# A change to a kernel

A Trainium2 kernel in raw Bass. Each change is traced through the code before it is run; then its result is given, and at the end why.

## The inputs

From the reference program:

~~~python
D_MODEL = 1024
BATCH = 1
SEQ = 256
DEPTH = 1
DEC_BATCH = 8
DEC_SEQ = 1
PAST_LEN = 2048
PAGE_SIZE = 128
SSM_D_INNER = 2 * D_MODEL
SSM_HEADDIM = 64
SSM_HEADS = SSM_D_INNER // SSM_HEADDIM
SSM_GROUPS = 4
SSM_STATE = 128
SSM_CONV = 4
SSM_CHUNK = 128
SSM_CONV_CH = SSM_D_INNER + 2 * SSM_GROUPS * SSM_STATE
ATT_HEADS = 16
ATT_KV_HEADS = 4
ATT_GROUP = ATT_HEADS // ATT_KV_HEADS
ATT_HEAD_DIM = D_MODEL // ATT_HEADS
ATT_Q_DIM = ATT_HEADS * ATT_HEAD_DIM
ATT_KV_DIM = ATT_KV_HEADS * ATT_HEAD_DIM
WINDOW = 128
ROPE_THETA = 10000.0
MEM_LEN = 256
MEM_HEADS = 4
MEM_HEAD_DIM = D_MODEL // MEM_HEADS
MEM_Q_DIM = MEM_HEADS * MEM_HEAD_DIM
MOE_GROUPS = 4
MOE_EXPERTS_PER_GROUP = 8
MOE_EXPERTS = MOE_GROUPS * MOE_EXPERTS_PER_GROUP
MOE_TOP_K = 2
MOE_D_FF = 256
N_BRANCHES = 3
EPS = 1e-6
OFF_Z = N_BRANCHES * D_MODEL
OFF_XBC = OFF_Z + SSM_D_INNER
OFF_DT = OFF_XBC + SSM_CONV_CH
OFF_Q = OFF_DT + SSM_HEADS
OFF_K = OFF_Q + ATT_Q_DIM
OFF_V = OFF_K + ATT_KV_DIM
~~~

The reference program's inputs, by name, type and shape:

~~~text
x_prompt: float32 [1, 256, 1024]
x_sample: float32 [8, 1, 1024]
state_conv: float32 [1, 8, 3, 3072]
state_ssm: float32 [1, 8, 32, 64, 128]
cache_swa_k: float32 [1, 8, 128, 4, 64]
cache_swa_v: float32 [1, 8, 128, 4, 64]
cache_mem_k: float32 [1, 8, 256, 4, 256]
cache_mem_v: float32 [1, 8, 256, 4, 256]
mem_prompt: float32 [1, 256, 1024]
norm1_g: float32 [1, 1024]
w_in: float32 [1, 1024, 10784]
ssm_conv_w: float32 [1, 4, 3072]
ssm_conv_b: float32 [1, 3072]
ssm_dt_bias: float32 [1, 32]
ssm_a_log: float32 [1, 32]
ssm_d: float32 [1, 32]
ssm_norm_g: float32 [1, 2048]
att_q_norm_g: float32 [1, 64]
att_k_norm_g: float32 [1, 64]
att_sink: float32 [1, 16]
mem_norm_g: float32 [1, 1024]
w_mem_kv: float32 [1, 1024, 2048]
mem_q_norm_g: float32 [1, 256]
mem_k_norm_g: float32 [1, 256]
w_br_ssm: float32 [1, 2048, 1024]
w_br_swa: float32 [1, 1024, 1024]
w_br_mem: float32 [1, 1024, 1024]
w_out: float32 [1, 1024, 1024]
norm2_g: float32 [1, 1024]
w_router_group: float32 [1, 1024, 4]
b_router_group: float32 [1, 4]
w_router_expert: float32 [1, 1024, 32]
b_router_expert: float32 [1, 32]
w_exp_gate: float32 [1, 32, 1024, 256]
w_exp_up: float32 [1, 32, 1024, 256]
w_exp_down: float32 [1, 32, 256, 1024]
~~~

## The kernel

This version passes the check below. Parts that the changes do not touch are left out, as marked.

~~~python
from contextlib import ExitStack
import numpy as np
import concourse.bass as bass
from concourse import mybir
P = 128
D_MODEL = 1024
SEQ = 256
BATCH_S = 8
PAST_LEN = 2048
T = SEQ + BATCH_S
KT = D_MODEL // P
D_INNER = 2048
HEADDIM = 64
SSM_HEADS = 32
# ... lines 15 to 21 left out
HD = 64
# ... lines 23 to 25 left out
MEM_D = 256
# ... lines 27 to 31 left out
EPS = 1e-6
# ... lines 33 to 39 left out
ROUTES = GROUPS + EXPERTS
W_IN_AT, _at = {}, 0
W_IN_COLS = []
for _name, _off, _n in (("xbc", OFF_XBC, 12), ("k", OFF_K, 1), ("v", OFF_V, 1), ("q", OFF_Q, 4), ("mq", OFF_MQ, 4),
# ... lines 44 to 78 left out
    at = 0
# ... lines 80 to 83 left out
_place(
# ... lines 85 to 97 left out
    ("S", 3072),
    ("tab", TAB_W), ("vec", VEC_W),
    ("DT", 3 * SSM_HEADS), ("DTA", 3 * SSM_HEADS), ("AC", 2 * SSM_HEADS), ("WE", 2 * SSM_HEADS),
# ... lines 101 to 105 left out
def build_program(nc, ins, outs):
    ctx = ExitStack()
    with ctx:
# ... lines 109 to 119 left out
        at_s, at_g, at_c, at_xd, at_x, at_z = (MAP[n][0] for n in ("S", "G", "C", "XD", "X", "Z"))
# ... lines 121 to 140 left out
        psum = [ctx.enter_context(nc.psum_tensor(f"bank{i}", [P, 512], F32)) for i in range(8)]
# ... lines 142 to 144 left out
        def sem(name):
            if name not in sems:
                sems[name] = ctx.enter_context(nc.semaphore(name))
                counts[name] = 0
            return sems[name]
        def at(name, a=0, b=None, rows=P):
            off, n = MAP[name]
            b = n if b is None else b
            if name in apart:
                return apart[name][0:rows, a:b]
            return M[0:rows, off + a:off + b]
        def tiles(name, w, a=0, b=None, rows=P):
            return at(name, a, b, rows).rearrange("p (j w) -> p j w", w=w)
# ... lines 158 to 166 left out
        def each(ap, n):
            return ap.unsqueeze(1).to_broadcast([ap.shape[0], n, ap.shape[1]])
        def done(eng, instruction, name):
            s = sem(name)
            counts[name] += 1
            instruction.then_inc(s, 1)
            eng.wait_ge(s, counts[name])
        HN, X, C, Z = tiles("HN", T), tiles("X", T), tiles("C", T), tiles("Z", T)
        Q, KD, MQ, G = tiles("Q", T), tiles("KD", T), tiles("MQ", T), tiles("G", T)
        MK, MV, VT = tiles("MK", MEM), tiles("MV", D_MODEL), tiles("VT", KV * HD)
        XD = tiles("XD", D_INNER)
        DT, DTA, AC, WE = (tiles(n, SSM_HEADS) for n in ("DT", "DTA", "AC", "WE"))
        BT = tiles("BT", 4 * STATE)
        RS, TQ = at("RS"), at("TQ")
        EX = at("EX").rearrange("p (a j b) -> p a j b", a=2, b=BATCH_S)
        XS = tiles("XS", BATCH_S)
        ident = tab("ident")
        ones = tab("ones")
        XT, XSQ = tiles("X", T, 0, 8 * T), tiles("X", T, 8 * T, 16 * T)
        MT, MSQ = tiles("G", MEM, 0, 2048), tiles("G", MEM, 2048, 4096)
        MN = tiles("HN", MEM, 0, KT * MEM)
# ... lines 188 to 191 left out
        def low_part(eng, low, x, high):
            return eng.tensor_tensor(low, x, high.bitcast(F32), ALU.subtract)
        Q_SPLIT, MQ_SPLIT = (by_tiles(q_high, T), by_tiles(q_low, T)), (by_tiles(mq_high, T), by_tiles(mq_low, T))
        Y_SPLIT, OUT_SPLIT = (by_tiles(y_high, T), by_tiles(y_low, T)), (by_tiles(out_high, T), by_tiles(out_low, T))
        RSM = tiles("G", MEM, 4096, 5120)
        NEWC = at("G", 0, 27 * CONV_T).rearrange("p (j k) -> p j k", k=27)
        HIST = at("G", 648, 648 + 24 * CONV_T).rearrange("p (j b k) -> p j b k", b=BATCH_S, k=3)
        CB = tiles("G", 3 * P, 1224, 2760)
        KSQ, QSQ = tiles("G", T, 2760, 3816), tiles("G", T, 3816, 5928)
        EXB = at("TQ", 0, 2 * XS_T * BATCH_S).rearrange("p (a j b) -> p a j b", a=2, b=BATCH_S)
        DAS = at("S", 416, 448, 8)
        SBC = at("X", 4096, 5120, 8)
        HS = [at("X", 2048 * i, 2048 * (i + 1)).rearrange("p (j n) -> p j n", n=STATE) for i in range(2)]
        T2 = at("S", 0, 2048)
        BB = [at("S", 2048, 3072), at("X", 4096, 5120)]
        AC_ROWS = at("S", 704, 704 + SEQ, SSM_HEADS)
        AB = [at("X", 1024 * i, 1024 * (i + 1)).rearrange("p (q t) -> p q t", t=SEQ) for i in range(4)]
        SMS, PTS = [at("XD", 0, 1024), at("G", 5280, 6304)], [at("XD", 1024, 2048), at("G", 4256, 5280)]
# ... lines 210 to 220 left out
        RTOK = at("S", 224, 228)
        RSLOT = [at("S", 230 + i, 231 + i) for i in range(2)]
        WR = at("S", 256, 256 + KT * ROUTES).rearrange("p (k n) -> p k n", n=ROUTES)
        COMB = at("S", 600, 600 + 3 * (EXPERTS + QUAD)).rearrange("p (t e) -> p t e", e=EXPERTS + QUAD)
        MASK = mask_r[:, :].bitcast(F32).rearrange("p (t e) -> p t e", e=EXPERTS)
        PLACE = at("S", 840, 840 + 3 * (EXPERTS + QUAD)).rearrange("p (t e) -> p t e", e=EXPERTS + QUAD)
        ONE, *ONEW = (x.rearrange("p (t j s) -> p t j s", t=3, s=SLOTS) for x in (
            one_r[:, :].bitcast(F32), at("S", 2000, 2384), at("S", 2680, 3064)))
        BACK = at("S", 2400, 2400 + T)
        SG, ACTV = at("S", 256, 512), at("S", 1100, 1356)
# ... lines 231 to 235 left out
        assert mk_at + 16 * T <= MAP["S"][0] + 160
# ... lines 237 to 244 left out
        assert late + 3 * PIECE <= MAP["S"][0] + 160 and MAP["DT"][0] + PIECE <= MAP["ST"][0]
# ... lines 246 to 278 left out
        for i in range(4):
            chunks.append((("mq", i), [(cols(w_in, W_IN_AT["mq"] + i), 0, CW)]))
# ... lines 281 to 301 left out
        def chunk(n):
            return tiles("W", CW, CHUNK * (n % WBUFS), CHUNK * (n % WBUFS + 1))
        split_number = {}
        for name, _ in chunks:
            for part in ((("kd", 0), name) if name == ("kd", 1) else (name,)):
                if part[0] in ("mem", "xbc", "kd", "q", "mq"):
# ... lines 308 to 361 left out
        HG = tiles("W", P, buffer_of[2], buffer_of[2] + 1024)
# ... lines 363 to 400 left out
        def wait_filled(eng, name):
            bank, n = place[name]
            eng.wait_ge(filled[bank], n + 1)
            return psum[bank]
# ... lines 405 to 422 left out
        def _(pe):
# ... lines 424 to 541 left out
            for i in range(4):
# ... lines 543 to 560 left out
                if i == 3:
# ... lines 562 to 566 left out
                    b = opened("acT", 7)
                    for half in range(2):
                        mm = pe.transpose(b[0:SSM_HEADS, P * half:P * (half + 1)], AC[:, half, :], ident)
                    full(mm, "acT")
            for i in range(4):
                for c in range(2):
                    split_tile(("mq", 2 * i + c), c, HN_SPLIT, T, ("mq", i))
            def ssd_y(u):
                pe.wait_ge(sem("decay_ready"), u + 1)
                D = tiles("S", 3 * P, 1536 * (u % 2), 1536 * (u % 2 + 1))
                b = opened(("y", u), 5)
                for q in range(4):
                    h = 4 * u + q
                    o = b[64 * (q % 2):64 * (q % 2) + 64, SEQ * (q // 2):SEQ * (q // 2 + 1)]
                    pe.matmul(o, XD[:, 0, HEADDIM * h:HEADDIM * (h + 1)], D[:, q, 0:SEQ], start=True, stop=False)
                    mm = pe.matmul(o[:, P:SEQ], XD[:, 1, HEADDIM * h:HEADDIM * (h + 1)], D[:, q, SEQ:3 * P],
# ... lines 583 to 704 left out
            def sample_swa_out():
# ... lines 706 to 708 left out
                for b_ in range(BATCH_S):
                    for g in range(KV):
                        mm = pe.matmul(psum[2][32 * g:32 * (g + 1), MEM_D:MEM_D + P], FOURS[:, g, b_, :],
                                       each(vc[:, b_, HD * g:HD * (g + 1)], 2),
# ... lines 713 to 796 left out
            def branch_half(bank, h, x, first, last, ready=None, ks=range(KT)):
                pe.wait_ge(sem("branch_low"), h + 1)
                high, low = branch_high(h), branch_raw(h, w_low)
                for k in ks:
                    if ready is not None:
                        pe.wait_ge(sem(ready), k + 1)
                    for i, (w, x_) in enumerate(((high, x[0]), (high, x[1]), (low, x[0]))):
                        mm = pe.matmul(bank[:, 0:T], w[:, k, :], x_[:, k, :],
                                       start=(first and k + i == 0), stop=(last and k == KT - 1 and i == 2))
# ... lines 806 to 830 left out
            def route(k):
# ... lines 832 to 834 left out
                def token_squares(k, last):
                    for t, rows in parts:
                        mm = pe.matmul(psum[5][0:rows, 64 * t + 40:64 * t + 42], X1SQ[:, k % 2, P * t:P * t + rows],
                                       ones[:, 0:2], start=False, stop=(last and t == 1))
# ... lines 839 to 916 left out
            def gather_samples(half):
                o, last = psum[4 + half], one_r[0:40, 2 * P:3 * P]
                if half == 0:
                    mm = pe.matmul(o[:, :], last, sample_rows(0, 4)[0:40, :], start=False, stop=True)
                else:
                    pe.matmul(o[:, 0:256], last, sample_rows(4, 2)[0:40, :], start=False, stop=False)
                    mm = pe.matmul(o[:, 256:512], last, sample_rows(6, 2)[0:40, :], start=False, stop=True)
# ... lines 924 to 1194 left out
                        for j in range(QUAD):
                            part_used(*used, j)
                            load_late(kind, q, j)
                else:
                    with sp.Fori(0, QUADS // 2 - 1) as it:
                        for b in range(2):
                            q = it * 2 + b + 2
                            next_pieces("gate", q, b)
                            next_pieces("up", q, b)
                            next_pieces("down", q - 1, 1 - b)
                    sp.wait_ge(sem("down_filled1"), (QUADS - 1) * rounds)
                    for j in range(QUAD):
                        load_late("down", QUADS - 1, j)
                for first, end in ((0, 4), (4, 6), (6, KT)):
                    sp.wait_ge(sem("tile_added"), 2 + KT * QUADS * rounds - (KT - end))
                    sp.dma_start(outs["yT"][:, first:end, :], X1[:, first:end, :]).then_inc(sem("y_out"), 16)
            by_rounds(sp, experts)
            sp.wait_ge(sem("y_out"), 48)
        @block.gpsimd
        def _(pool):
            pool.wait_ge(sem("mem_normed"), 2)
            pool.wait_ge(sem("mem_squared"), 1)
            pool.dma_start(HIST, ins["histT"]).then_inc(sem("hist_in"), 16)
            for i in range(4):
                for c in range(2):
                    wait_drained(pool, ("mv", i, c))
            pool.dma_start(outs["p_mem_v"], MV).then_inc(sem("p_mem_out"), 16)
            pool.wait_ge(sem("mk_ready"), 2)
            pool.dma_start(outs["p_mem_kT"], MK).then_inc(sem("p_mem_out"), 16)
            for t in range(3):
                wait_drained(pool, ("v", t))
            pool.dma_start(outs["p_swa_v"], VT[:, 1, :]).then_inc(sem("p_v_out"), 16)
            pool.dma_start(outs["s_swa_v"][0:1, :].rearrange("o (b n) -> (o b) n", b=BATCH_S), VT[0:BATCH_S, 2, :]
                           ).then_inc(sem("s_v_out"), 16)
            pool.dma_start(outs["s_swa_v"][1:P, :], ins["swa_v"][1:P, :]).then_inc(sem("s_v_out"), 16)
            pool.wait_ge(sem("new_conv"), 1)
            pool.dma_start(outs["newconvT"], NEWC).then_inc(sem("small_out"), 16)
            def load_state(b):
                if b >= 2:
                    pool.wait_ge(sem(f"s_ssm_out{b % 2}"), 16 * (b // 2))
                pool.dma_start(HS[b % 2], ins["state_ssm"][b].rearrange("(j p) n -> p j n", p=P)
# ... lines 1236 to 1242 stand in the diff
            def load_bc(b):
                pool.dma_start(BB[b % 2], bc_rows[b:b + 1, :].to_broadcast([P, 1024])).then_inc(sem(f"bb_in{b % 2}"), 16)
            wait_drained(pool, "acT")
            pool.dma_start(ac_rows[0:1, :].rearrange("o (h t) -> (o h) t", t=SEQ), AC_ROWS
                           ).then_inc(sem("ac_rows_out"), 16)
            pool.wait_ge(sem("conv_active"), 3)
            pool.wait_ge(sem("new_conv"), 1)
            pool.wait_ge(sem("ac_rows_out"), 16)
            for u in range(8):
                load_segments(u)
# ... lines 1253 to 1261 stand in the diff
            pool.wait_ge(sem("qk_ready"), 12)
            pool.dma_start(outs["p_swa_kT"], KD[0:64, :, P:SEQ]).then_inc(sem("small_out"), 16)
            for g in range(4):
                wait_drained(pool, ("state", g))
            load_bc(0)
            pool.dma_start(outs["p_ssm"].rearrange("(j p) n -> p j n", p=P),
                           at("S", 0, 2048).rearrange("p (j n) -> p j n", n=STATE)).then_inc(sem("p_ssm_out"), 16)
            def store_state(b):
                pool.wait_ge(sem("state_new"), b + 1)
                pool.dma_start(outs["s_ssm"][b].rearrange("(j p) n -> p j n", p=P), HS[b % 2]
                               ).then_inc(sem(f"s_ssm_out{b % 2}"), 16)
            for b in range(BATCH_S):
                store_state(b)
                if b + 2 < BATCH_S:
                    pool.wait_ge(sem("sample_y"), b + 1)
                    load_bc(b + 2)
                    load_state(b + 2)
                if b == 2:
                    for part in range(2):
                        pool.wait_ge(sem("new_key"), part + 1)
                        pool.dma_start(outs["s_swa_kT"][part], RING[part][0:64, :]).then_inc(sem(f"s_k_out{part}"), 16)
            pool.wait_ge(sem("samples_done"), 1)
            pool.dma_start(WR, ins["w_router"].rearrange("(k p) n -> p k n", p=P)).then_inc(sem("router_in"), 16)
            for name, n in (("p_mem_out", 32), ("p_v_out", 16), ("small_out", 32), ("p_ssm_out", 16),
                            ("s_ssm_out0", 64), ("s_ssm_out1", 64), ("s_k_out0", 16), ("s_k_out1", 16), ("s_v_out", 32)):
                pool.wait_ge(sem(name), n)
        @block.scalar
        def _(act):
            a = nc.scalar
            def evac(name, dst, n, rows=P, src=None):
                b = wait_filled(act, name)
                drains(a.activation(dst, b[0:rows, 0:n] if src is None else src(b), ACT.Copy), name)
            def rstd(name, dst, width, n, preload=False):
                b = wait_filled(act, name)
                if preload:
                    a.preload_act_table_set("natural_log_exp_and_others")
                drains(a.activation(dst, b[:, 0:n], ACT.Ln, scale=1.0 / width, bias=EPS), name)
                wait_drained(act, name)
                done(act, a.activation(dst, dst, ACT.Exp, scale=-0.5), "rstd")
            halves_made = [0]
            def highs(end):
# ... lines 1303 to 1329 left out
            for i in range(4):
                for mt in range(2):
                    b = wait_filled(act, ("mv", i, mt))
                    drains(a.activation(MV[:, mt, CW * i:CW * (i + 1)], b[:, 0:CW], ACT.Copy,
                                        scale=at("ST", 62 + mt, 63 + mt)), ("mv", i, mt))
# ... lines 1335 to 1341 left out
            E1, U1, L1 = (at("S", 96 * i, 96 * (i + 1)) for i in range(1, 4))
            act.wait_ge(sem("dt_zeroed"), 1)
            b = wait_filled(act, "dt")
            a.activation(at("S", 0, 64), b[:, 0:64], ACT.Copy)
            drains(a.activation(at("S", 64, 96, BATCH_S), b[0:BATCH_S, 64:96], ACT.Copy), "dt")
            for j in range(CONV_T):
                evac(("xbc", j), X[:, j, :], T)
                highs(16 + j + 4)
                if j == 1:
                    act.wait_ge(sem("dt_minus_abs"), 1)
                    done(act, a.activation(E1, E1, ACT.Exp), "dt_exp")
                if j == 3:
                    act.wait_ge(sem("dt_one_plus"), 1)
                    done(act, a.activation(L1, U1, ACT.Ln), "dt_ln")
                    a.activation(at("S", 384, 384 + 32), vec("a_log"), ACT.Exp).then_inc(sem("a_exp"), 1)
                if j == 6:
                    act.wait_ge(sem("dta"), 1)
                    a.activation(DAS, DTA[0:8, 2, :], ACT.Exp).then_inc(sem("da_exp"), 1)
                if j == 18:
                    silu_conv(0)
            for j in range(KV):
                evac(("kd", j), KD[:, j, :], T)
                highs(40 + j + 4)
            wait_drained(act, ("kd", 3))
            a.activation(KSQ, KD, ACT.Square).then_inc(sem("qk_squared"), 1)
            for t, rows in enumerate((P, P, BATCH_S)):
                evac(("v", t), VT[0:rows, t, :], CW, rows)
            for j in range(8):
                evac(("q", j), Q[:, j, :], T)
                highs(44 + j + 4)
                if j == 1:
                    silu_conv(1)
            wait_drained(act, ("q", 7))
            a.activation(QSQ, Q, ACT.Square).then_inc(sem("qk_squared"), 1)
            for j in range(8):
                evac(("mq", j), MQ[:, j, :], T)
                if j == 0:
                    evac("acT", AC_ROWS, SEQ, SSM_HEADS)
                highs(52 + j + 4)
                if j == 3:
                    silu_conv(2)
            a.preload_act_table_set("natural_log_exp_and_others")
            act.wait_ge(sem("to_end"), 1)
            a.activation(WE, WE, ACT.Exp).then_inc(sem("end_decay"), 1)
            def branch_rounded(h):
                n = number[BRANCH[h // 2]]
                act.wait_ge(chunk_in[n % WBUFS], chunk_value[n])
# ... lines 1389 to 1394 stand in the diff
                    g, blk = u // 2, u % 2
                    evac(("o", u), Q[:, 2 * g:2 * g + 2, P * blk:P * (blk + 1)], 256,
                         src=lambda b: b[:, 0:256].rearrange("p (j q) -> p j q", j=2))
                if 27 <= i < 31:
                    h = i - 27
                    evac(("mo", h), MQ[:, 2 * h:2 * h + 2, 0:SEQ], 512,
                         src=lambda b: b[:, :].rearrange("p (j q) -> p j q", j=2))
                if 14 <= i < 22:
                    u = i - 14
                    width, st = P * (u % 2 + 1), 40 * (u % 2)
                    act.wait_ge(sem("swa_max"), u + 1)
                    for k in range(4):
                        p = SMS[u % 2][:, 256 * k:256 * k + width]
                        a.activation(p, p, ACT.Exp, bias=at("ST", st + 4 + k, st + 5 + k),
                                     accum_out=at("ST", st + 8 + k, st + 9 + k))
                    a.activation(at("ST", st + 12, st + 16), at("ST", st + 12, st + 16), ACT.Exp).then_inc(sem("exps"), 1)
                if 24 <= i < 28:
                    h = i - 24
                    act.wait_ge(sem("mem_max"), h + 1)
                    b, p = wait_filled(act, ("ms", h)), SMS[h % 2]
                    st = 20 + 6 * (h % 2)
                    a.activation(p[:, 0:MEM], b[:, 0:MEM], ACT.Exp, bias=at("ST", st, st + 1), scale=MEM_D ** -0.5,
                                 accum_out=at("ST", st + 2, st + 3))
                    a.activation(p[:, MEM:2 * MEM], b[:, MEM:2 * MEM], ACT.Exp, bias=at("ST", st + 1, st + 2),
                                 scale=MEM_D ** -0.5, accum_out=at("ST", st + 3, st + 4)).then_inc(sem("exps"), 1)
                if i < 40:
                    evac(("zg", i), Z[:, i, :] if i < 16 else G[:, i - 16, :], T)
                if i == 4:
                    for half in range(2):
                        evac(("btok", half), BT[:, half, :], 512)
# ... lines 1425 to 1433 stand in the diff
                    rstd(("qk_ss", i), RS, HD, T)
                if i == 9:
                    wait_filled(act, ("qk_ss", 7))
                    wait_drained(act, ("mq", 7))
                    a.activation(QSQ, MQ, ACT.Square).then_inc(sem("mq_squared"), 1)
                if 10 <= i < 14:
                    if i == 10:
                        wait_filled(act, ("y", 7))
                    g = i - 10
                    evac(("state", g), at("S", 512 * g, 512 * (g + 1)), 512)
                if i in (12, 13):
                    for h in (2 * i - 24, 2 * i - 23):
                        if h == 0:
                            act.wait_ge(sem("qk_ready"), 12)
                        else:
                            act.wait_ge(sem("mq_scaled"), h + 1)
                        rstd(("ss_mq", h), RS, MEM_D, T)
                if 14 <= i < 38 and (i - 14) % 3 == 0:
                    b_ = (i - 14) // 3
                    act.wait_ge(sem(f"state_in{b_ % 2}"), 16 * (b_ // 2 + 1))
                    for j in range(XS_T):
                        h = HS[b_ % 2][:, j, :]
                        last = a.activation(h, h, ACT.Copy, scale=EX[:, 1, j, b_:b_ + 1])
                    last.then_inc(sem("state_decayed"), 1)
                if i == 28:
                    wait_drained(act, ("zg", 15))
                    a.activation(at("Z"), at("Z"), ACT.Silu).then_inc(sem("z_active"), 1)
                if i == 31:
                    act.wait_ge(sem("y_gated"), 1)
                    a.activation(Z[:, :, 0:SEQ], C[:, 0:XS_T, 0:SEQ], ACT.Square).then_inc(sem("y_squared"), 1)
                if i == 24:
                    act.wait_ge(sem("sample_max"), 1)
                    b = wait_filled(act, "s_scores")
                    a.activation(SSM[:, 0:MEM], b[:, 0:MEM], ACT.Exp, bias=at("ST", 32, 33),
                                 scale=MEM_D ** -0.5, accum_out=at("ST", 34, 35)).then_inc(sem("sexp0"), 1)
                    a.activation(SSM[:, MEM:MEM + P], b[:, MEM:MEM + P], ACT.Exp, bias=at("ST", 33, 34),
                                 scale=HD ** -0.5, accum_out=at("ST", 35, 36)).then_inc(sem("sexp1"), 1)
                    a.activation(at("ST", 36, 37), at("ST", 36, 37), ACT.Exp).then_inc(sem("sample_exps"), 1)
                if i == 37:
                    wait_filled(act, "spt")
                    evac("s_out", SSM, 384)
# ... lines 1475 to 1483 left out
                if i == 38:
# ... lines 1485 to 1489 left out
                    for hh in range(2):
# ... lines 1491 to 1493 left out
                        last = a.activation(dst, src, ACT.Copy)
                    drains(last, "s_back")
# ... lines 1496 to 1550 left out
            a.activation(RTOK[:, 0:2], b[:, 0:P].rearrange("p (t n) -> p t n", n=64)[:, :, 40], ACT.Ln,
                         scale=1.0 / D_MODEL, bias=EPS)
            done(act, a.activation(RTOK[0:BATCH_S, 2:3], b[0:BATCH_S, 168:169], ACT.Ln, scale=1.0 / D_MODEL, bias=EPS),
                 "rtok")
            done(act, a.activation(RTOK, RTOK, ACT.Exp, scale=-0.5), "rtok")
# ... lines 1556 to 1560 left out
            done(act, a.activation(at("S", 1100, 1112), at("S", 1100, 1112), ACT.Exp), "route_exp")
            done(act, a.activation(at("S", 1112, 1115), at("S", 1112, 1115), ACT.Exp), "route_exp")
# ... lines 1563 to 1569 left out
            def experts(rounds):
                def gate_silu(n, which):
# ... lines 1572 to 1574 left out
                    a.activation(SG, psum[0][:, 0:D_FF], ACT.Silu, scale=RSLOT[which]).then_inc(sem("silu"), 1)
# ... lines 1576 to 1593 left out
        def _(dve):
# ... lines 1595 to 1597 left out
            v.memset(at("S", 0, 96), 0.0).then_inc(sem("dt_zeroed"), 1)
            dve.wait_ge(sem("vectors_in"), 16)
            def normed(out, x, r, gain, n):
                for k in range(KT):
                    last = v.scalar_tensor_tensor(out[:, k, 0:n], x[:, k, 0:n], vec(gain, k, k + 1), r,
                                                  ALU.mult, ALU.mult)
                link(last)
            dve.wait_ge(sem("mem_in"), 16)
            for k in range(KT):
                last = v.tensor_scalar(MN[:, k, :], MT[:, k, :], vec("gmem", k, k + 1), None, ALU.mult)
            link(last)
# ... lines 1609 to 1639 left out
            def memory_keys():
                for h in range(MEM_H):
                    dve.wait_ge(sem("rstd"), 3 + h)
                    for dt in range(2):
                        t = MK[:, 2 * h + dt, :]
                        last = v.scalar_tensor_tensor(t, t, vec("gmk", dt, dt + 1), RSM[:, h, :], ALU.mult, ALU.mult)
                last.then_inc(sem("mk_ready"), 1)
# ... lines 1647 to 1649 left out
            def conv(batch, back):
                js = range(4 * batch, 4 * (batch + 1))
                if back == 0:
                    for j in js:
                        wait_drained(dve, ("xbc", j))
                        last = v.tensor_scalar(C[:, j, 0:SEQ], X[:, j, 0:SEQ], tap(j, 3), vec("conv_b", j, j + 1),
                                               ALU.mult, ALU.add)
                else:
                    dve.wait_ge(sem("conv_tap"), 4 * batch + back)
                    for j in js:
                        last = v.scalar_tensor_tensor(C[:, j, back:SEQ], X[:, j, 0:SEQ - back], tap(j, 3 - back),
                                                      C[:, j, back:SEQ], ALU.mult, ALU.add)
                last.then_inc(sem("conv_tap"), 1)
            def conv_samples(batch):
                js = range(8 * batch, 8 * (batch + 1))
                cs, xs_ = C[:, js[0]:js[-1] + 1, SEQ:T], X[:, js[0]:js[-1] + 1, SEQ:T]
                tmp = at("S", 512, 512 + 64).rearrange("p (j b) -> p j b", b=BATCH_S)
# ... lines 1667 to 1676 left out
            R0, E1, U1, L1 = (at("S", 96 * i, 96 * (i + 1)) for i in range(4))
            AEXP = at("S", 384, 416)
            R3 = R0.rearrange("p (t h) -> p t h", t=3)
            dve.wait_ge(sem("tables_in"), 16)
            for h in range(12, 60):
# ... lines 1682 to 1685 left out
                if h == 19:
                    wait_drained(dve, "dt")
                    link(v.tensor_tensor(R3, R3, each(vec("dt_bias"), 3), ALU.add))
                    link(v.tensor_scalar(E1, R0, -1.0, None, ALU.mult))
                    done(dve, v.tensor_tensor(E1, E1, R0, ALU.min), "dt_minus_abs")
                if h == 21:
                    dve.wait_ge(sem("dt_exp"), 1)
                    done(dve, v.tensor_scalar(U1, E1, 1.0, None, ALU.add), "dt_one_plus")
                    link(v.tensor_scalar(at("S", 448, 544), U1, -1.0, None, ALU.add))
                    link(v.tensor_scalar(at("S", 544, 640), at("S", 448, 544), 0.0, None, ALU.is_equal))
                    link(v.tensor_tensor(at("S", 448, 544), at("S", 448, 544), at("S", 544, 640), ALU.add))
                    link(v.reciprocal(at("S", 448, 544), at("S", 448, 544)))
                if h == 23:
                    dve.wait_ge(sem("dt_ln"), 1)
                    link(v.tensor_tensor(L1, L1, at("S", 544, 640), ALU.add))
                    link(v.tensor_tensor(L1, L1, E1, ALU.mult))
                    link(v.tensor_tensor(L1, L1, at("S", 448, 544), ALU.mult))
                    link(v.tensor_scalar(R0, R0, 0.0, None, ALU.max))
                    link(v.tensor_tensor(at("DT"), R0, L1, ALU.add))
                    dve.wait_ge(sem("a_exp"), 1)
                    link(v.tensor_tensor(DTA, DT, each(AEXP, 3), ALU.mult))
                    done(dve, v.tensor_scalar(at("DTA"), at("DTA"), -1.0, None, ALU.mult), "dta")
                if 24 <= h < 54:
                    if (h - 24) % 5 < 4:
                        conv((h - 24) // 5, (h - 24) % 5)
                    elif h in (33, 43, 53):
                        conv_samples((h - 33) // 10)
                    elif h == 38:
                        memory_keys()
                if h == 50:
                    link(v.memset(at("TQ", 0, 2 * XS_T * BATCH_S), 0.0))
                    b = wait_filled(dve, "acum")
                    link(v.tensor_copy(at("AC"), b[:, 0:64]))
                    drains(v.tensor_tensor(WE, each(b[:, 64:96], 2), AC, ALU.subtract), "acum")
                    b = wait_filled(dve, "dt_turned")
                    for hh in range(2):
                        rows = slice(64 * hh, 64 * hh + XS_T)
                        turned = b[rows, 0:2 * BATCH_S].rearrange("p (a b) -> p a b", a=2)
                        own = tab("ident")[rows, 64 * hh:64 * hh + XS_T]
                        link(v.tensor_tensor(EXB[rows], turned.unsqueeze(2).to_broadcast([XS_T, 2, XS_T, BATCH_S]),
                                             own.unsqueeze(1).unsqueeze(3).to_broadcast([XS_T, 2, XS_T, BATCH_S]),
                                             ALU.mult))
                    drains(v.memset(at("ST", 62, 63), 0.0), "dt_turned")
                    wait_drained(dve, "acum")
                    done(dve, v.tensor_scalar(at("WE"), at("WE"), 0.0, None, ALU.min), "to_end")
                if h == 56:
# ... lines 1732 to 1737 stand in the diff
            done(dve, v.tensor_copy(NEWC[:, :, 24:27], X[:, :, SEQ - 3:SEQ]), "new_conv")
            dve.wait_ge(sem("qk_squared"), 2)
            done(dve, v.tensor_scalar(at("KD"), at("KD"), vec("gk"), None, ALU.mult), "qk_scaled")
            done(dve, v.tensor_scalar(at("Q"), at("Q"), vec("gq"), None, ALU.mult), "qk_scaled")
            dve.wait_ge(sem("conv_active"), 3)
            link(v.tensor_tensor(XS, C[:, 0:XS_T, SEQ:T], EX[:, 0, :, :], ALU.mult))
            def tokens_of_x(j):
                for half in range(2):
                    b = wait_filled(dve, ("xtok", half, j))
                    drains(v.tensor_tensor(XD[:, half, 512 * j:512 * (j + 1)].rearrange("p (h d) -> p h d", d=HEADDIM),
                                           b[:, :].rearrange("p (h d) -> p h d", d=HEADDIM),
                                           over(DT[:, half, 8 * j:8 * (j + 1)], HEADDIM), ALU.mult),
                           ("xtok", half, j))
            for g in range(4):
# ... lines 1752 to 1774 stand in the diff
                    j = 2 * u + q
                    last = v.scalar_tensor_tensor(C[:, j, 0:SEQ], C[:, j, 0:SEQ], vec("ssm_d", j, j + 1),
                                                  b[:, SEQ * q:SEQ * (q + 1)], ALU.mult, ALU.add)
                drains(last, ("y", u))
            def rotate(j):
                src = Q[:, j, :] if j < 8 else KD[:, j - 8, :]
                b = wait_filled(dve, ("qk_rot", j))
                drains(v.tensor_tensor(TQ, b[:, 0:T], tab("sin"), ALU.mult), ("qk_rot", j))
                wait_drained(dve, ("qk_rot", j))
                link(v.tensor_tensor(src, src, tab("cos"), ALU.mult))
                link(v.tensor_tensor(src, src, TQ, ALU.add))
            def rotated(j):
                src = Q[:, j, :] if j < 8 else KD[:, j - 8, :]
                dve.wait_ge(sem("rstd"), 7 + j)
                done(dve, v.tensor_tensor(src, src, RS, ALU.mult), "qk_ready")
            EYE8 = tab("eye8").rearrange("p (b c) -> p b c", b=8)
            def swa_max(u):
                g, blk = u // 2, u % 2
                width, st = P * (blk + 1), 40 * blk
                if u >= 2:
                    for back in range(u % 2 + 1):
                        wait_filled(dve, ("pt", u - 2, back))
                for hh in range(2):
                    b = wait_filled(dve, ("s", u, hh))
                    for jj in range(2):
                        k = 2 * jj + hh
                        h = 4 * g + k
                        last = v.tensor_tensor_reduce(SMS[u % 2][:, 256 * k:256 * k + width],
                                                      b[:, 256 * jj:256 * jj + width],
                                                      tab("window")[:, 0:width], HD ** -0.5, vec("sink", h, h + 1),
                                                      ALU.add, ALU.max, at("ST", st + k, st + k + 1))
                    drains(last, ("s", u, hh))
                    wait_drained(dve, ("s", u, hh))
                link(v.tensor_scalar(at("ST", st + 4, st + 8), at("ST", st, st + 4), -1.0, None, ALU.mult))
                done(dve, v.tensor_tensor(at("ST", st + 12, st + 16), vec("sink", 4 * g, 4 * g + 4), at("ST", st, st + 4),
                                          ALU.subtract), "swa_max")
            def swa_probs(u):
                width, st = P * (u % 2 + 1), 40 * (u % 2)
                total = at("ST", st + 8, st + 12)
                dve.wait_ge(sem("exps"), u + 1)
                link(v.tensor_tensor(total, total, at("ST", st + 12, st + 16), ALU.add))
# ... lines 1816 to 1831 left out
                     "mem_max")
            def mem_probs(h):
                st = 20 + 6 * (h % 2)
                dve.wait_ge(sem("exps"), 8 + h + 1)
                drains(v.reciprocal(at("ST", st + 2, st + 4), at("ST", st + 2, st + 4)), ("ms", h))
                wait_drained(dve, ("ms", h))
                p = SMS[h % 2][:, 0:2 * MEM].rearrange("p (q m) -> p q m", q=2)
                done(dve, v.tensor_tensor(p, p, over(at("ST", st + 2, st + 4), MEM), ALU.mult), "probs")
            def mem_turned(h):
                wait_filled(dve, ("mo", h - 2) if h >= 2 else ("o", 6 + h))
                b = wait_filled(dve, ("mpt", h))
                drains(v.tensor_copy(PTS[h % 2][:, 0:512], b[:, :]), ("mpt", h))
            def sample(b_, piece):
                H = HS[b_ % 2]
                if piece == 0:
                    if b_ == 0:
                        dve.wait_ge(sem("p_ssm_out"), 16)
                    dve.wait_ge(sem(f"bb_in{b_ % 2}"), 16 * (b_ // 2 + 1))
                    t2 = T2.rearrange("p (g j n) -> p g j n", g=4, n=STATE)
                    bcast = BB[b_ % 2][:, 0:512].rearrange("p (g n) -> p g n", g=4).unsqueeze(2).to_broadcast([P, 4, 4, STATE])
                    xdt = XS[:, :, b_].rearrange("p (g j) -> p g j", g=4).unsqueeze(3).to_broadcast([P, 4, 4, STATE])
                    link(v.tensor_tensor(t2, bcast, xdt, ALU.mult))
                elif piece == 1:
                    dve.wait_ge(sem("state_decayed"), b_ + 1)
                    h2 = H.rearrange("p j n -> p (j n)")
                    done(dve, v.tensor_tensor(h2, h2, T2, ALU.add), "state_new")
                else:
                    t2 = T2.rearrange("p (g j n) -> p g j n", g=4, n=STATE)
                    bcast = BB[b_ % 2][:, 512:1024].rearrange("p (g n) -> p g n", g=4).unsqueeze(2).to_broadcast(
                        [P, 4, 4, STATE])
                    h4 = H.rearrange("p (g j) n -> p g j n", g=4)
                    link(v.tensor_tensor(t2, h4, bcast, ALU.mult))
                    done(dve, v.tensor_reduce(EX[:, 0, :, b_], T2.rearrange("p (j n) -> p j n", n=STATE), AX.X,
                                              ALU.add), "sample_y")
            def branch_lows(first, end):
                for h in range(first, end):
                    dve.wait_ge(sem("branch_rounded"), h + 1)
                    low_part(v, branch_raw(h, w_low), branch_raw(h), branch_high(h)).then_inc(sem("branch_low"), 1)
            for i in range(40):
                if 1 <= i < 9:
                    decays(i - 1)
                if 1 <= i < 13:
# ... lines 1874 to 1881 stand in the diff
                    y_add(i - 1)
                if i < 12:
                    rotate(i)
                if i == 9:
                    dve.wait_ge(sem("end_decay"), 1)
                    for g in range(4):
                        x4 = XD[:, :, 512 * g:512 * (g + 1)].rearrange("p t (h d) -> p t h d", d=HEADDIM)
                        we = WE[:, :, 8 * g:8 * (g + 1)].unsqueeze(3).to_broadcast([P, 2, 8, HEADDIM])
                        v.tensor_tensor(x4, x4, we, ALU.mult).then_inc(sem("xd_weighed"), 1)
                if i == 10:
                    dve.wait_ge(sem("mq_squared"), 1)
                    done(dve, add_halves(QSQ), "mq_scaled")
                if i in (12, 13):
                    for h in (2 * i - 24, 2 * i - 23):
                        dve.wait_ge(sem("rstd"), 19 + h)
                        for dt in range(2):
                            t = MQ[:, 2 * h + dt, :]
                            last = v.scalar_tensor_tensor(t, t, vec("gmq", dt, dt + 1), RS, ALU.mult, ALU.mult)
                        done(dve, last, "mq_scaled")
                    if i == 13:
                        done(dve, v.tensor_scalar(at("ST", 61, 62), RS[:, 0:1], 0.0, None, ALU.mult), "mq_ready")
                        wait_filled(dve, ("state", 3))
                if 16 <= i < 24:
                    swa_turned(i - 16)
                if 26 <= i < 30:
                    mem_turned(i - 26)
                if 15 <= i < 23:
                    swa_probs(i - 15)
                if 25 <= i < 29:
                    mem_probs(i - 25)
                if 14 <= i < 22:
                    swa_max(i - 14)
                if 24 <= i < 28:
                    mem_max(i - 24)
                if i == 14:
                    link(v.memset(ZEROS, 0.0))
                    link(v.tensor_tensor(EIGHTS, MQ[:, :, SEQ:T].unsqueeze(3).to_broadcast([P, 8, 8, 8]),
                                         EYE8.unsqueeze(1).to_broadcast([P, 8, 8, 8]), ALU.mult))
                    eye_half = tab("eye8_half").rearrange("p (b c h) -> p b c h", b=8, h=2)
                    for g in range(KV):
                        own = FOURS[:, g].rearrange("p b (c j h) -> p b c j h", j=2, h=2)
                        for j in range(2):
                            q_ = Q[:, 2 * g + j, SEQ:T].unsqueeze(2).unsqueeze(3).to_broadcast([P, 8, 8, 2])
                            last = v.tensor_tensor(own[:, :, :, j, :], q_, eye_half, ALU.mult)
                    done(dve, last, "sample_queries")
# ... lines 1927 to 1946 left out
                if i == 24:
# ... lines 1948 to 1953 left out
                    link(v.tensor_tensor(at("ST", 36, 37), vec("sink_col"), at("ST", 33, 34), ALU.subtract))
# ... lines 1955 to 1964 left out
                if i == 26:
# ... lines 1966 to 1969 left out
                    for g in range(KV):
                        own = FOURS[:, g].rearrange("p b (c h) -> p b c h", h=4)
                        pt = b[:, MEM + 32 * g:MEM + 32 * (g + 1)].rearrange("p (c h) -> p c h", h=4)
                        last = v.tensor_tensor(own, pt.unsqueeze(1).to_broadcast([P, 8, 8, 4]),
                                               EYE8.unsqueeze(3).to_broadcast([P, 8, 8, 4]), ALU.mult)
                    drains(last, "spt")
# ... lines 1976 to 2028 left out
            for i in range(2):
                last = v.tensor_scalar(X1H[:, i, T:T + 24], tab("ones")[:, 0:24], 0.0, None, ALU.mult)
            link(last)
# ... lines 2032 to 2055 left out
            def r(a_, n, w=None):
                ap = at("S", 1100 + a_, 1100 + a_ + n)
# ... lines 2058 to 2065 left out
            for t, rows in enumerate((P, P, BATCH_S)):
                last = v.scalar_tensor_tensor(LG[0:rows, t, :], b[0:rows, 64 * t:64 * t + ROUTES],
                                              RTOK[0:rows, t:t + 1], vec("route_b", rows=rows), ALU.mult, ALU.add)
            drains(last, "route")
            wait_drained(dve, "route")
            def first_best(src, width, order, mx, eq, out):
                link(v.tensor_reduce(mx, src, AX.X, ALU.max))
                link(v.tensor_tensor(eq, src, over(mx, width), ALU.is_equal))
                link(v.tensor_tensor(eq, eq, each(tab(order), 3), ALU.mult))
# ... lines 2075 to 2084 left out
            link(v.tensor_tensor(D8, ZS, over(MX, PER_GROUP), ALU.subtract))
# ... lines 2086 to 2090 left out
            done(dve, v.tensor_tensor(D4, LG[:, :, 0:GROUPS], over(MXG, GROUPS), ALU.subtract), "chosen")
# ... lines 2092 to 2137 left out
            def experts(rounds):
# ... lines 2139 to 2150 left out
                def add_tiles(n, last=False):
# ... lines 2152 to 2154 left out
                    if not last:
                        store_downed()
                    for m in range(KT):
                        if last and m == 4:
# ... lines 2159 to 2318 left out
~~~

## The check

Each version is built for the chip and then run in the instruction-level simulator with its race detector on. The run must end, and the outputs must be finite and agree with the reference within bounds. A version can fail by a data race, a semaphore race, a deadlock, NaN or inf, wrong values, a read of memory that it has not written, or a refusal by the build. The simulator fills memory that was never written with NaN and refuses most reads of bytes that still belong to an earlier tile.

## Change 1, to the kernel above

~~~diff
--- before.py
+++ after.py
@@ -1236,7 +1236,7 @@
                                ).then_inc(sem(f"state_in{b % 2}"), 16)
             def load_segments(u):
                 if u >= 4:
-                    pool.wait_ge(sem("segments"), u - 3)
+                    pool.wait_ge(sem("decay_exp"), u - 3)
                 pool.dma_start(at("X", 1024 * (u % 4), 1024 * (u % 4 + 1)),
                                ac_rows[0:1, 1024 * u:1024 * (u + 1)].to_broadcast([P, 1024])
                                ).then_inc(sem(f"ab_in{u % 4}"), 16)
@@ -1253,9 +1253,9 @@
             for a in range(2):
                 wait_drained(pool, ("sbc", a))
             pool.dma_start(bc_rows[:, :], SBC).then_inc(sem("bc_rows_out"), 16)
-            pool.wait_ge(sem("segments"), 6)
+            pool.wait_ge(sem("decay_exp"), 6)
             load_state(0)
-            pool.wait_ge(sem("segments"), 8)
+            pool.wait_ge(sem("decay_exp"), 8)
             load_state(1)
             pool.wait_ge(sem("bc_rows_out"), 16)
             load_bc(1)
@@ -1389,6 +1389,19 @@
                 if h >= 4:
                     wait_branch_half(act, h - 4)
                 a.activation(branch_high(h), branch_raw(h), ACT.Copy).then_inc(sem("branch_rounded"), 1)
+            def decays_exp(u):
+                if u >= 2:
+                    wait_filled(act, ("y", u - 2))
+                else:
+                    act.wait_ge(sem("sums_negated"), 1)
+                    wait_filled(act, ("mq", 7))
+                act.wait_ge(sem(f"ab_in{u % 4}"), 16 * (u // 4 + 1))
+                D = tiles("S", 3 * P, 1536 * (u % 2), 1536 * (u % 2 + 1))
+                for q in range(4):
+                    h, o = 4 * u + q, AB[u % 4][:, q, :]
+                    a.activation(D[:, q, 0:SEQ], o, ACT.Exp, bias=AC[:, 0, h:h + 1])
+                    last = a.activation(D[:, q, SEQ:3 * P], o[:, P:SEQ], ACT.Exp, bias=AC[:, 1, h:h + 1])
+                last.then_inc(sem("decay_exp"), 1)
             for i in range(42):
                 if 17 <= i < 25:
                     u = i - 17
@@ -1425,9 +1438,7 @@
                     for k in range(2):
                         evac(("sbc", k), SBC[:, 512 * k:512 * (k + 1)], 512, 8)
                 if i < 8:
-                    act.wait_ge(sem("segments"), i + 1)
-                    D = at("S", 1536 * (i % 2), 1536 * (i % 2 + 1))
-                    a.activation(D, D, ACT.Exp).then_inc(sem("decay_exp"), 1)
+                    decays_exp(i)
                 if i < 12:
                     if i:
                         act.wait_ge(sem("qk_ready"), i)
@@ -1732,6 +1743,8 @@
                     b = wait_filled(dve, "ex")
                     drains(v.tensor_copy(at("EX"), b[:, 0:256]), "ex")
                     wait_drained(dve, "ex")
+                    wait_filled(dve, "acT")
+                    v.tensor_scalar(at("AC"), at("AC"), -1.0, None, ALU.mult).then_inc(sem("sums_negated"), 1)
             new = NEWC[:, :, 0:24].rearrange("p j (b k) -> p j b k", k=3)
             link(v.tensor_copy(new[:, :, :, 0:2], HIST[:, :, :, 1:3]))
             link(v.tensor_copy(new[:, :, :, 2], X[:, :, SEQ:T]))
@@ -1752,23 +1765,10 @@
                 b = wait_filled(dve, ("cb", g))
                 drains(v.tensor_tensor(CB[:, g, :], b[:, 0:3 * P], tab("causal"), ALU.mult), ("cb", g))
                 wait_drained(dve, ("cb", g))
-            def segments(u):
-                if u >= 2:
-                    wait_filled(dve, ("y", u - 2))
-                D = tiles("S", 3 * P, 1536 * (u % 2), 1536 * (u % 2 + 1))
-                if u == 0:
-                    wait_filled(dve, ("mq", 7))
-                dve.wait_ge(sem(f"ab_in{u % 4}"), 16 * (u // 4 + 1))
-                for q in range(4):
-                    h, o = 4 * u + q, AB[u % 4][:, q, :]
-                    v.tensor_scalar(D[:, q, 0:SEQ], o, AC[:, 0, h:h + 1], 0.0, ALU.subtract, ALU.min)
-                    last = v.tensor_scalar(D[:, q, SEQ:3 * P], o[:, P:SEQ], AC[:, 1, h:h + 1], 0.0,
-                                           ALU.subtract, ALU.min)
-                done(dve, last, "segments")
             def decays(u):
                 dve.wait_ge(sem("decay_exp"), u + 1)
                 D = tiles("S", 3 * P, 1536 * (u % 2), 1536 * (u % 2 + 1))
-                done(dve, v.tensor_tensor(D, D, each(CB[:, u // 2, :], 4), ALU.mult), "decay_ready")
+                done(dve, v.scalar_tensor_tensor(D, D, 1.0, each(CB[:, u // 2, :], 4), ALU.min, ALU.mult), "decay_ready")
             def y_add(u):
                 b = wait_filled(dve, ("y", u))
                 for q in range(2):
@@ -1874,8 +1874,6 @@
                     rotated(i - 1)
                 if i == 0:
                     tokens_of_x(i)
-                if i < 8:
-                    segments(i)
                 if 1 <= i < 4:
                     tokens_of_x(i)
                 if 1 <= i < 9:
~~~

### Trace

1. The hunks in order.
- Pool `load_segments`: for u>=4 the wait moves from `segments` to `decay_exp`, value u-3. It guards `X` 1024*(u%4).
- Pool: the waits before `load_state(0)` and `load_state(1)` become `decay_exp` 6 and 8 (HS in `X` 0:4096).
- ACT: new `decays_exp(u)` reads AB (`X`) and AC, writes D (`S` 0:1536 or 1536:3072), and waits on `("y", u-2)`, or on `sums_negated` and `("mq", 7)`, then on `ab_in`.
- ACT loop: the wait on `segments` and the in-place Exp are replaced by `decays_exp(i)`.
- DVE h==56: waits for `acT` filled, negates AC in place, increments `sums_negated`.
- DVE: `segments` is removed; `decays` becomes a min with 1.0 followed by a multiply by CB.
- DVE loop: the call of `segments(i)` is removed.

2. Arithmetic. Before, D = exp(min(o - AC, 0)) * CB. Now D = min(exp(o + (-AC)), 1.0) * CB. Exp is monotone, so the two agree. The Trainium skill's ScalarE page gives `func(scale * in + bias)` with one fused rounding; with scale 1 the sum rounds as the subtraction did. Column q of head 4u+q uses `AC[:, 0, h:h+1]` for 0:256 and `AC[:, 1, h:h+1]` for 256:384 with `o[:, P:SEQ]`. These are the removed indices, so the values match wherever exp is finite.

3. Can exp overflow? Row s of the first block takes t from 0 to 255. For t<s the argument is the positive sum of |dt*A| over up to 127 steps, and the old `min 0` removed it. Overflow needs a sum above about 88. A mean dt*A of 0.7 would reach it. The distributions of `a_log` and `dt_bias` are not printed. If inf appears, `min(inf, 1.0)` is 1.0, and CB is 0 there by `tab("causal")`, so the product is 0 and not NaN. The outputs stay finite. What remains is whether an inf inside D is itself refused. The stated check names finite outputs, and the printed lines do not settle more.

4. Does the negation of AC come too early for a reader? Printed readers of the AC before its negation are the WE subtraction at h==50, the PE transposes of `AC[:, half, :]`, and the old `segments`. WE precedes `wait_drained(dve, "acum")`. The transposes end in `full(mm, "acT")` on the second transpose, and matmuls complete in program order. DVE then passes `wait_filled(dve, "acT")` before writing. AC_ROWS comes from the PSUM result, so it holds the sums before the negation. Each reader is either finished or works from its own copy.

5. Does waiting on `acT` at h==56 close a cycle? PE issues acT at i==3 of a loop that appears to be the q loop; its remaining lines are left out. It comes before the mq tiles. `highs(16+j+4)`, `highs(40+j+4)`, `highs(44+j+4)` and `highs(52+j+4)` put q at splits 44..51 and mq at 52..59. PE therefore needs low parts up to 51 before acT, and DVE has passed those by h==56. ACT's `silu_conv(2)` comes after acT, and `ex` is drained just before the new wait. The transposes need AC, written at h==50. No printed line before acT needs DVE work beyond h==56.

6. First trips of `decays_exp`. At u=0, ACT waits `sums_negated` >= 1, `("mq", 7)` filled and `ab_in0` >= 16. Pool issues load 0 only after `ac_rows_out` 16, so the DMA reading AC_ROWS at `S` 704:960 has ended before D 0:1536 is overwritten. The conv temporary at `S` 512:576 is used by DVE up to h==53, before h==56 in DVE order and before `conv_active` 3, which Pool waits on. DAS at `S` 416:448 feeds `dt_turned`, whose filled count DVE has awaited at h==50. PE's users of `S` up to mq are covered by `("mq", 7)`. At u=1, `S` 1536:3072 has the same guards.

7. Middle trip, u=4. ACT waits `("y", 2)` filled. PE read D(2) only after `decay_ready` 3, which DVE gives after its in-place multiply. So the ACT write into `S` 0:1536 follows both. `ab_in0` must reach 32; Pool issued load 4 after `decay_exp` >= 1. That increment sits on the last activation of u=0, and the skill calls ScalarE a strict FIFO, so all eight reads of AB[0] are behind it. DVE no longer reads AB.

8. Last trips. u=7 waits `("y", 5)`. That needs `decay_ready` 6, from DVE trip i=6, which needs `decay_exp` 6 from ACT i=5. All of that precedes ACT i=7. Pool's load 7 needs `decay_exp` 4, from i=3. `load_state(0)` overwrites AB 0 and 1, last read at u=4 and u=5; value 6 covers both. `load_state(1)` overwrites AB 2 and 3, last read at u=6 and u=7; value 8 covers both. No circular wait results.

9. Removed order: ACT used to inherit DVE's progress through `segments`. What might have leaned on it? The SBC copy writes `X` 4096:5120, while DVE reads X samples for NEWC. Pool waits `new_conv` 1 before any AB load, so ACT gets that order through `ab_in`. RS is written at i=0 by `rstd`; its readers in `rotated` wait on `rstd`, and later trips wait on `qk_ready` i. Z tiles go to the `Z` area, which DVE's XS, cb and token work does not name; overlaps in MAP are left out. The state copy into `S` at i==10 still waits `("y", 7)`.

10. DVE side. `decays(u)` waits `decay_exp` u+1 before reading ACT's D. It is called from i=1, so DVE trip 0 now runs only `tokens_of_x(0)` and `rotate(0)`. No later DVE instruction reads or writes AC, so the missing `link` there costs nothing. ACT does read AC, and only behind `sums_negated`.

11. Operands. Bias is a [128,1] fp32 SBUF scalar. The input is SBUF of 256 or 128 columns and the output matches it. `scalar_tensor_tensor(D, D, 1.0, each(CB..., 4), ALU.min, ALU.mult)` has shapes [128, 4, 384] on all tensors, all in SBUF from partition 0, with an immediate fp32 scalar. The skill allows immediates. The in-place output walks exactly as its input does. The preloaded natural_log_exp set contains exp.

12. No printed wait on `segments` survives; left-out lines could hold one, but none is assumed. The riskiest new access is the ACT write of D into `S` at u=0. It is closed by `ab_in0` together with `sums_negated` and `("mq", 7)`. The in-place negation of AC is closed by `wait_filled(dve, "acT")`. The one open concern is an inf in the masked half of D, which the min with 1.0 removes before any multiply. The forecast is a pass, with non-finite intermediates as the leading way to fail.

Verdict before the run: it passes the check (chance of passing: 68 in 100).

### Result

The version produced NaN or inf.

~~~text
NonfiniteError: dt.float32@M_set+3584:[[46903, 128], [1, 256]]_acted has 224 nonfinite elements, 0.68359375%
~~~

## Trying a fix

Step 3 found it: the 128 by 256 `_acted` access is the first activation of a head in `decays_exp`, and 224 of its 32768 elements overflow before `ALU.min` can act. The clamp must precede Exp: Relu of AC minus `o`, then Exp with scale -1.0.

~~~diff
--- before.py
+++ after.py
@@ -1394,5 +1394,4 @@
                     wait_filled(act, ("y", u - 2))
                 else:
-                    act.wait_ge(sem("sums_negated"), 1)
                     wait_filled(act, ("mq", 7))
                 act.wait_ge(sem(f"ab_in{u % 4}"), 16 * (u // 4 + 1))
@@ -1400,7 +1399,8 @@
                 for q in range(4):
                     h, o = 4 * u + q, AB[u % 4][:, q, :]
-                    a.activation(D[:, q, 0:SEQ], o, ACT.Exp, bias=AC[:, 0, h:h + 1])
-                    last = a.activation(D[:, q, SEQ:3 * P], o[:, P:SEQ], ACT.Exp, bias=AC[:, 1, h:h + 1])
-                last.then_inc(sem("decay_exp"), 1)
+                    a.activation(D[:, q, 0:SEQ], o, ACT.Relu, scale=-1.0, bias=AC[:, 0, h:h + 1])
+                    last = a.activation(D[:, q, SEQ:3 * P], o[:, P:SEQ], ACT.Relu, scale=-1.0, bias=AC[:, 1, h:h + 1])
+                done(act, last, "segments")
+                a.activation(D, D, ACT.Exp, scale=-1.0).then_inc(sem("decay_exp"), 1)
             for i in range(42):
                 if 17 <= i < 25:
@@ -1744,6 +1744,4 @@
                     drains(v.tensor_copy(at("EX"), b[:, 0:256]), "ex")
                     wait_drained(dve, "ex")
-                    wait_filled(dve, "acT")
-                    v.tensor_scalar(at("AC"), at("AC"), -1.0, None, ALU.mult).then_inc(sem("sums_negated"), 1)
             new = NEWC[:, :, 0:24].rearrange("p j (b k) -> p j b k", k=3)
             link(v.tensor_copy(new[:, :, :, 0:2], HIST[:, :, :, 1:3]))
~~~

Relu leaves a finite value of at least 0, so Exp sees nothing positive and cannot overflow. `done` on `segments` orders Exp after the Relu writes. AC keeps its sign; `to_end` orders its write before ACT, and `ab_in0` follows `new_conv`, which covers the DVE use of `S`. New risks are Relu missing from the active table set, and a race in later trips that the early stop hid. Both weigh less than the cure. Chance of passing: 82 in 100.

The patched version passed the check.

The offset in the message cannot be matched to a buffer from the printed lines, because the offsets in `MAP` are left out, and the memory attention's Exp calls are also 128 by 256. The patch leaves those calls alone and changes `decays_exp`, so its pass supports the reading. The pass confirms that a clamp before Exp removes the 224 nonfinite elements, and no later race showed; the patched version was not run on a chip. It cures the fault and keeps `segments` off DVE. It gives up the single Exp pass with the sum folded into its bias: ACT now runs Relu, waits on itself through `done`, then runs Exp. The min with 1.0 in `decays` is now redundant and could go.

## Why change 1 failed

The check refused the result of one activation, not an output of the kernel. To pass it, the argument of this exponential must stay where the result is finite, masked elements included. Before the change, `ALU.subtract, ALU.min` with 0.0 in `segments` kept every exponent at or below zero. The change moved the clamp to `decays`, a later instruction on DVE, after the activations that it had protected.

On a chip, by arithmetic, `min(inf, 1.0)` gives the 1.0 that exp(0) gave before, and a large finite saturation would give it too. Only the checker objects. The ScalarE page gives +Inf→+Inf for exp but does not state the result for a large finite input, and a chip was not run.

The trace in hindsight. Step 3 asked the right question, then set it aside: "The outputs stay finite" and "The stated check names finite outputs". It left open "whether an inf inside D is itself refused", and the forecast was still a pass, although the check also lists "NaN or inf" as a failure without limiting it to outputs. Step 12 repeated this with "the min with 1.0 removes before any multiply", while the nonfinite value already exists when the activation writes D.

Step 3 had the needed arithmetic: 127 steps at a mean of 0.7 make 88.9. The input values are not printed. But the removed min stood before Exp and the new one stands after it, which shows the loss of protection.

Step 3 also leaned on zeros in `tab("causal")`, whose contents are not printed. They are not needed: the clamped factor is 1.0 in both versions.

To carry over. When a clamp is moved from before an exponential to after it, check that the exponential's result stays finite without it, over the masked elements too. This simulator rejects a nonfinite activation result even if a later instruction would remove it.
